# A change to a kernel

A Trainium2 kernel in raw Bass. Each change is traced through the code before it is run; then its result is given, and at the end why.

## The inputs

From the reference program:

~~~python
D_MODEL = 1024
BATCH = 1
SEQ = 256
DEPTH = 1
N_MIXERS = 4
HEAD_DIM = 64
N_Q_HEADS = D_MODEL // HEAD_DIM
N_KV_HEADS = 4
GQA_GROUP = N_Q_HEADS // N_KV_HEADS
ATTN_Q_DIM = N_Q_HEADS * HEAD_DIM
ATTN_KV_DIM = N_KV_HEADS * HEAD_DIM
ATTN_IN_DIM = ATTN_Q_DIM + 2 * ATTN_KV_DIM
SWA_WINDOW = 128
SWA_BLOCK = 128
MOBA_BLOCK = 256
MOBA_TOP_K = 3
MOBA_Q_CHUNK = 64
GLA_HEADS = 4
GLA_KEY_DIM = D_MODEL // (2 * GLA_HEADS)
GLA_VAL_DIM = D_MODEL // GLA_HEADS
GLA_GATE_RANK = 16
GLA_GATE_TEMP = 16.0
GLA_IN_DIM = 2 * GLA_HEADS * GLA_KEY_DIM + 2 * GLA_HEADS * GLA_VAL_DIM + GLA_GATE_RANK
HGRN_EXPAND = 128
HGRN_HEADS = D_MODEL // HGRN_EXPAND
HGRN_KEY_DIM = HGRN_EXPAND
HGRN_VAL_DIM = D_MODEL // HGRN_HEADS
HGRN_IN_DIM = 4 * D_MODEL
LIN_CHUNK = 64
D_FF = ((8 * D_MODEL + 3 * 256 - 1) // (3 * 256)) * 256
RMS_EPS = 1e-6
DEPTH_2 = 2
N_EVEN = (DEPTH_2 + 1) // 2
N_ODD = DEPTH_2 // 2
A_WIDTH = D_MODEL // 2
A_HEADS = 4
A_HEAD_DIM = A_WIDTH // A_HEADS
C_NOPE = 64
def setup_inputs(seed=0):
    out = dict(first_inputs(seed))
    for name, value in second_inputs(seed + 1).items():
        if name != "x":
            out[name + "_2"] = value
    return out
def setup_inputs(seed=0):
    import zlib
    import numpy as np
    out = dict(_drawn_inputs(seed))
    spreads = {}
    factors = {'norm_mix': 3.932,
     'norm_ffn': 3.049,
     'ab_norm_2': 3.131,
     'ab_head_g_2': 8.0,
     'ab_v_g_2': 6.694,
     'ab_bs_2': 6.406,
     'c_norm_2': 8.0,
     'c_q_g_2': 8.0,
     'c_kv_g_2': 8.0,
     'ffn_norm_2': 2.67,
     'final_norm_2': 2.84}
    for name, (base, spread) in spreads.items():
        noise = np.random.default_rng([zlib.crc32(name.encode()), seed]).standard_normal(out[name].shape)
        drawn = base * np.exp(spread * noise) if base else spread * noise
        out[name] = __import__('jax').numpy.asarray(drawn.astype(out[name].dtype))
    for name, factor in factors.items():
        out[name] = (out[name] * factor).astype(out[name].dtype)
    return out
~~~

## The kernel

This version passes the check below. Parts that the changes do not touch are left out, as marked.

~~~python
import math
from contextlib import ExitStack
import concourse.bass as bass
from concourse import mybir
F32 = mybir.dt.float32
F32R = mybir.dt.float32r
I32 = mybir.dt.int32
ALU = mybir.AluOpType
ACT = mybir.ActivationFunctionType
AX = mybir.AxisListType.X
P = 128
SEQ = 256
NT = SEQ // P
DM = 1024
KT = DM // P
EPS = 1e-6
NQH, NKV, HD = 16, 4, 64
SWA_COLS = P + 2 * P
BIG = 3.0e38
FF1 = 2816
FF2 = 4096
CW = 256
N1 = FF1 // CW
N2 = FF2 // CW
AH, AD = 4, 128
AW = AH * AD
BG = 4
CONV = 5
CH, CN, CR, CV = 16, 64, 32, 64
CD = CN + CR
QL, KVL = 384, 256
# ... lines 32 to 37 left out
SLOTS = 4
SLOT = 2048
class Chunk:
    def __init__(self, index, slot, use, prev, shape):
        self.index, self.slot, self.use, self.prev, self.shape = index, slot, use, prev, shape
def weight_schedule():
    uses = {s: [] for s in range(SLOTS)}
    count = [0]
    cycle = list(range(SLOTS))
    at = [0]
    sched = {}
    def add(phase, shape, slot=None):
        if slot is None:
            slot = cycle[at[0] % SLOTS]
            at[0] += 1
        c = count[0]
        count[0] += 1
        prev = uses[slot][-1] if uses[slot] else None
        sched.setdefault(phase, []).append(Chunk(c, slot, len(uses[slot]), prev, shape))
        uses[slot].append(c)
# ... lines 58 to 61 left out
    up, spare, gate, down = [cycle[(at[0] + i) % SLOTS] for i in range(SLOTS)]
    add("ffn1", (KT, CW), up)
    add("ffn1", (KT, CW), spare)
    for _ in range(N1 - 2):
        add("ffn1", (KT, CW), gate)
        add("ffn1", (2, DM), down)
        add("ffn1", (KT, CW), up)
    add("ffn1", (KT, CW), gate)
# ... lines 70 to 79 stand in the diff
        add(phase, (KT, CW))
        add(phase, (KT, CW))
        for _ in range(N2 - 2):
            add(phase, (2, DM))
            add(phase, (KT, CW))
# ... lines 85 to 87 left out
    for n in (KVL + CR, KVL + CR, QL, QL):
        add("c_in", (KT // 2, n))
    for _ in range(2):
        add("c_ukv", (KVL // P, DM))
    for _ in range(QUADS):
        add("c_uq", (QL // P, 4 * CD))
# ... lines 94 to 102 stand in the diff
        def sb(name, shape, dt=F32):
            return ctx.enter_context(nc.sbuf_tensor(name, shape, dt))
        w_raw = [sb(f"w_raw{s}", [P, SLOT]) for s in range(SLOTS)]
        w_hi = [sb(f"w_hi{s}", [P, SLOT], F32R) for s in range(SLOTS)]
        w_lo = [sb(f"w_lo{s}", [P, SLOT], F32R) for s in range(SLOTS)]
        def view(ring, ch):
            k, n = ch.shape
            return ring[ch.slot][:, 0:k * n].rearrange("p (k n) -> p k n", k=k)
        x_res = sb("x_res", [P, NT, DM])
        x_norm = sb("x_norm", [P, NT, DM])
        xT_hi = sb("xT_hi", [P, NT, KT, P], F32R)
        xT_lo = sb("xT_lo", [P, NT, KT, P], F32R)
        gain = sb("gain", [P, 2, DM])
        ff_hi = [sb(f"ff_hi{i}", [P, 2, SEQ], F32R) for i in range(2)]
        ff_lo = [sb(f"ff_lo{i}", [P, 2, SEQ], F32R) for i in range(2)]
        ident = sb("ident", [P, P])
# ... lines 119 to 127 left out
        ssq = sb("ssq", [P, NT, 2])
# ... lines 129 to 132 left out
        minus_half = sb("minus_half", [P, 16])
        one = sb("one", [AH, 1])
        sinks = sb("sinks", [P, NQH])
        pcols = sb("pcols", [P, 48])
# ... lines 137 to 145 left out
        used = [0]
        def take(parts, *shape):
            n = math.prod(shape)
            a = arena[0:parts, used[0]:used[0] + n]
            used[0] += n
            assert used[0] <= ARENA, used[0]
            if len(shape) == 1:
                return a
            names = "abcd"[:len(shape)]
            return a.rearrange(f"p ({' '.join(names)}) -> p {' '.join(names)}",
                               **{names[i]: shape[i] for i in range(len(shape))})
        ff_act = take(P, 2, SEQ)
        ff_h = take(P, 2, SEQ)
        squares = take(P, NT, DM)
        used[0] = 0
# ... lines 161 to 173 left out
        swa_R = take(P, SEQ)
# ... lines 175 to 177 left out
        used[0] = 0
        PADW = SEQ + CONV - 1
        ab_pad = take(P, 8, PADW)
        ab_cv = take(P, 8, SEQ)
        ab_v1 = take(P, NT, AH, AD + 1)
        ab_u = take(P, BG, SEQ)
        ab_vb = take(P, NT, BG * P)
        ab_sig = take(P, AH, SEQ)
        ab_e = take(P, 2, 2, SWA_COLS)
        num_at = used[0]
# ... lines 188 to 190 left out
        ab_ms = take(P, 8)
        ab_rs = take(P, 8)
        ab_t = take(P, NT, 4, AH)
# ... lines 194 to 199 stand in the diff
        g_B = take(AH, 2, SEQ)
        g_M = take(AH, 2, SEQ)
        g4 = x_norm[0:AH, 0, :].rearrange("p (k t) -> p k t", k=4)
        g_am = x_norm[0:AH, 1, :].rearrange("p (k t) -> p k t", k=4)
        g_nM = x_norm[0:AH, 0, 0:2 * SEQ].rearrange("p (d t) -> p d t", d=2)
        used[0] = 0
# ... lines 206 to 226 left out
        used[0] = pT_at
# ... lines 228 to 233 left out
        psum = ctx.enter_context(nc.psum_tensor("bank", [P, 8, 512], F32))
        bank = [psum[:, i] for i in range(8)]
        S = {n: ctx.enter_context(nc.semaphore(n)) for n in (
            "hi_done lo_done mm_done acc_done head_loaded head_hi head_lo x0_loaded x1_loaded sinks_loaded small_loaded ws_loaded pos_loaded "
# ... lines 238 to 245 stand in the diff
            "g_raw_ready g4_loaded g_abs_ready g_ln_ready g_rows_ready g_cols_psum g_cols_ready g_em_ready "
            "qk_padded conv_begun conv_ready qk_ready v1_ready u_ready vb_ready sig_ready "
# ... lines 248 to 254 left out
        ).split()}
        loaded = [ctx.enter_context(nc.semaphore(f"slot{s}_loaded")) for s in range(SLOTS)]
        block = ctx.enter_context(nc.Block())
# ... lines 258 to 264 stand in the diff
        LAT_COLS = (slice(0, QL), slice(QL, QL + KVL))
        LAT_TILES = (slice(0, 3), slice(3, 5))
        LAT_BANK = (1, 0, 3, 2)
        V_BANK = ((4, 6), (5, 4))
        K_BANK = ((3, 1), (5, 0))
# ... lines 270 to 287 stand in the diff
        def quarter_bank(q):
            return bank[q][:, 0:2 * P]
# ... lines 290 to 319 left out
        def _(sp):
# ... lines 321 to 364 left out
            with sp.Fori(0, N1 - 3) as it:
                load(c[5], gu[:, :, it + 2], it, 3)
                load(c[6], dn[:, it + 1], it, 3)
                load(c[7], gu[:, :, it + (N1 + 2)], it, 3)
            load(c[-4], gu[:, :, N1 - 1])
            load(c[-3], gu[:, :, 2 * N1 - 1])
            load(c[-2], dn[:, N1 - 2])
# ... lines 372 to 378 stand in the diff
            for i, ch in zip(AB_OUT_ORDER, sched["ab_out"]):
                load(ch, w[:, i])
# ... lines 381 to 394 left out
            for i, ch in enumerate(sched["c_in"]):
                at, half = ((QL, KVL + CR), (0, QL))[i // 2], slice(4 * (i % 2), 4 * (i % 2) + 4)
# ... lines 397 to 414 left out
        def _(pool):
            chain = [0]
            def step(ins):
                chain[0] += 1
                ins.then_inc(S["pool_chain"], 1)
                pool.wait_ge(S["pool_chain"], chain[0])
# ... lines 421 to 423 left out
            def norm(*order):
                for n, t in order:
                    pool.wait_ge(S["ssq_ready"], half_turn(n, t, 1))
                    step(pool.tensor_scalar(mean_sq[:, t:t + 1], ssq[:, t, 0:1], ssq[:, t, 1:2], EPS, ALU.add, ALU.add))
                    pool.tensor_tensor(rstd[:, t:t + 1], mean_sq[:, t:t + 1], minus_half[:, 0:1],
                                       ALU.pow).then_inc(S["rstd_ready"], 1)
# ... lines 430 to 441 left out
            last.then_inc(S["consts_ready"], 1)
            norm((0, 0), (0, 1))
            pool.wait_ge(S["rstd_ready"], NT)
            pool.tensor_copy(swa_rb, rstd[:].unsqueeze(2).broadcast_to([P, NT, P])).then_inc(S["swa_rb_ready"], 1)
            def next_gain(n):
                pool.wait_ge(S["xn_ready"], xn_turn(n, 1, 1))
                pool.wait_ge(S["gain_loaded"], 16 * (n + 1))
# ... lines 449 to 453 left out
            for at, sign, op in ((0, -1, ALU.is_ge), (P, 1, ALU.is_gt), (2 * P, -1, ALU.is_ge)):
                d = dist[:, at:at + P]
                ins = pool.affine_select(out=d, in_=d, compare_op=op, fill=BIG, base=0,
                                         pattern=[[sign, P]], channel_multiplier=-sign)
                ins.then_inc(S["dist_step"], 1)
            pool.wait_ge(S["gain_loaded"], 16)
# ... lines 460 to 468 stand in the diff
            def masks(h):
                pool.wait_ge(S["e_exp"], 4 * (h + 1))
# ... lines 471 to 475 left out
            def group_rstd(sumsq, ready, count=1, at=slice(0, 8)):
                pool.wait_ge(S[sumsq], count)
                step(pool.tensor_scalar(ab_ms[:, at], ab_ss[:, at], 1.0 / P, EPS, ALU.mult, ALU.add))
                pool.tensor_tensor(ab_rs[:, at], ab_ms[:, at], minus_half[:, at], ALU.pow).then_inc(S[ready], 1)
# ... lines 480 to 507 left out
        def _(act):
            chain = [0]
            def step(ins):
                chain[0] += 1
                ins.then_inc(S["act_chain"], 1)
                act.wait_ge(S["act_chain"], chain[0])
            act.dma_start(gain_rows[:], t_in["norm_mix"][0].rearrange("(k c) -> k c", c=P)).then_inc(S["gain_rows_loaded"], 16)
            split = [0]
            def high(ch, it=0, stride=0):
                act.wait_ge(loaded[ch.slot], 16 * (ch.use + 1) + it * (16 if stride else 0))
                if ch.prev is not None:
                    act.wait_ge(S["mm_done"], ch.prev + 1 + it * stride)
                act.activation(view(w_hi, ch), view(w_raw, ch), ACT.Copy).then_inc(S["hi_done"], 1)
            def high_half(ch, half):
                if half == 0:
                    act.wait_ge(loaded[ch.slot], 16 * (ch.use + 1))
                    act.wait_ge(S["mm_done"], ch.prev + 1)
                ins = act.activation(view(w_hi, ch)[:, half], view(w_raw, ch)[:, half], ACT.Copy)
                if half:
                    ins.then_inc(S["hi_done"], 1)
            def high_upto(index):
                while split[0] < min(index, n_chunks):
                    high(order[split[0]])
                    split[0] += 1
            def sum_squares(n, t, js=(0, 1)):
                for j in js:
                    if n == 0:
# ... lines 535 to 545 stand in the diff
                for half in halves:
                    act.wait_ge(S["t_psum"], 4 * n + 2 * t + half + 1)
                    act.activation(xT_hi[:, t, 4 * half:4 * half + 4, :].rearrange("p k c -> p (k c)"),
                                   bank[2 * t + half][:], ACT.Copy).then_inc(S["xTh_ready"], 1)
            def enter(use, n, early, then):
                sum_squares(n, 0)
                transposed_high(use, 0, (0,))
                sum_squares(n, 1, (0,))
                transposed_high(use, 0, (1,))
                sum_squares(n, 1, (1,))
                high_upto(early)
                transposed_high(use, 1)
                high_upto(then)
# ... lines 559 to 563 left out
            def scaled_high(t, q):
                act.wait_ge(*quarter("head_t", "t_psum", t, q))
                for i in range(2):
                    k = 2 * q + i
                    last = act.activation(xT_hi[:, t, k, :], quarter_bank(q)[:, i * P:(i + 1) * P], ACT.Copy,
                                          scale=gain_cols[:, k:k + 1])
                last.then_inc(quarter("head_xh", "xTh_ready", t, q)[0], 1)
# ... lines 571 to 594 left out
            def swa_probabilities(g):
                act.wait_ge(S["swa_nmax"], g + 1)
                for j in range(4):
                    h = 4 * g + j
                    for t, (a, b) in enumerate(SWA_PARTS):
                        s = swa_s[:, g % 2, j, a:b]
                        act.activation(s, s, ACT.Exp, bias=swa_nm[:, t, h:h + 1],
                                       accum_out=swa_sum[:, t, h:h + 1]).then_inc(S["swa_probs"], 1)
# ... lines 603 to 656 left out
            silu_gate(c[-7], N1 - 2)
            high(c[-4])
            hidden_high(N1 - 2)
# ... lines 660 to 713 stand in the diff
                act.wait_ge(S["mm_done"], ch.index + 1)
                act.activation(ab_u[:, 2 * i:2 * i + 2, :], pairs(9 + i), ACT.Gelu_apprx_tanh).then_inc(S["u_ready"], 1)
            def output_gate(i):
                ch = c[11 + i]
                act.wait_ge(S["mm_done"], ch.index + 1)
                act.activation(ab_sig[:, 2 * i:2 * i + 2, :], pairs(11 + i), ACT.Sigmoid).then_inc(S["sig_ready"], 1)
            def decay_weights(h):
                act.wait_ge(S["nM_psum"], h + 1)
                b = bank[h % 2]
                for d, t, src, at in ((0, 0, 0, 0), (0, 1, P, 2 * P), (1, 0, SEQ, 0), (1, 1, SEQ, P)):
                    n = SEQ if (d, t) in ((0, 0), (1, 1)) else P
                    act.activation(ab_e[:, h % 2, d, at:at + n], b[:, src:src + n], ACT.Exp,
                                   bias=ab_t[:, t, d, h:h + 1]).then_inc(S["e_exp"], 1)
            def numerators(h):
                for d in range(2):
                    act.wait_ge(S["num_psum"], 2 * h + d + 1)
                    act.activation(ab_num[:, d, h], bank[4 + d][:, 0:2 * (AD + 1)].rearrange("p (t v) -> p t v", t=NT),
                                   ACT.Copy).then_inc(S["num_ready"], 1)
# ... lines 732 to 808 left out
            def latent_squares(i):
# ... lines 810 to 817 left out
                act.activation(x_norm[:, t, a], bank[4 + 2 * t + 1 - j][:, 0:a.stop - a.start], ACT.Square,
                               scale=(QL, KVL)[j] ** -0.5, accum_out=c_ss[:, t, j:j + 1]).then_inc(S["c_ssq"], 1)
# ... lines 820 to 878 left out
            def probabilities(p):
# ... lines 880 to 882 left out
                for e in range(2):
                    h = 2 * p + e
                    for t in range(NT):
                        at = slice(t * SEQ, (t + 1) * SEQ)
                        act.activation(c_p[:, p % 2, e, at], bank[score_bank(p, e)][:, at], ACT.Exp, scale=-1.0,
                                       bias=c_nm[:, p, e, t:t + 1], accum_out=c_sum[:, t, h:h + 1]).then_inc(S["c_probs"], 1)
# ... lines 889 to 917 left out
        def _(dve):
            chain = [0]
            def step(ins):
                chain[0] += 1
                ins.then_inc(S["dve_chain"], 1)
                dve.wait_ge(S["dve_chain"], chain[0])
            dve.memset(warm, 0.0).then_inc(S["warm_ready"], 1)
            split = [0]
# ... lines 926 to 929 left out
            def low_half(ch, half):
                if half == 0:
                    dve.wait_ge(S["hi_done"], ch.index + 1)
                ins = dve.tensor_tensor(view(w_lo, ch)[:, half], view(w_raw, ch)[:, half],
# ... lines 934 to 936 left out
            def low_upto(index):
                while split[0] < min(index, n_chunks):
                    low(order[split[0]])
                    split[0] += 1
            def normalise(n, t, dst):
                dve.wait_ge(S["gain_loaded"], 16 * n)
                dve.wait_ge(S["rstd_ready"], rstd_turn[n, t])
                for d in HALF_D:
                    dve.scalar_tensor_tensor(out=dst[:, t, d], in0=x_res[:, t, d], scalar=rstd[:, t:t + 1],
                                             in1=gain[:, n % 2, d], op0=ALU.mult, op1=ALU.mult).then_inc(S["xn_ready"], 1)
            def transposed_low(n, t, halves=(0, 1)):
                for half in halves:
                    dve.wait_ge(S["xTh_ready"], 4 * n + 2 * t + half + 1)
                    k = slice(4 * half, 4 * half + 4)
                    dve.tensor_tensor(xT_lo[:, t, k, :].rearrange("p k c -> p (k c)"), bank[2 * t + half][:],
                                      xT_hi[:, t, k, :].rearrange("p k c -> p (k c)").bitcast(F32),
                                      ALU.subtract).then_inc(S["xTl_ready"], 1)
            def add_residual(n, t, js=(0, 1)):
                for j in js:
                    d = HALF_D[j]
                    if (t, j) == (1, 1):
# ... lines 958 to 964 stand in the diff
                        ins = dve.tensor_tensor(x_res[:, t, d], x_res[:, t, d], bank[4 + 2 * t + j][:], ALU.add)
                    ins.then_inc(S["resid_ready"], 1)
            def enter(use, n, early, then):
                add_residual(n, 0)
                normalise(n, 0, x_norm)
                add_residual(n, 1, (0,))
                transposed_low(use, 0, (0,))
                add_residual(n, 1, (1,))
                transposed_low(use, 0, (1,))
                normalise(n, 1, x_norm)
                low_upto(early)
                transposed_low(use, 1)
                low_upto(then)
            def gained(n, t, j):
                d = HALF_D[j]
                dve.wait_ge(S["gain_loaded"], 16 * n)
                dve.wait_ge(S["resid_ready"], 4 * additions[n] + 2 * t + j + 1)
                dve.tensor_tensor(x_norm[:, t, d], x_res[:, t, d], gain[:, n % 2, d], ALU.mult).then_inc(S["xn_ready"], 1)
# ... lines 983 to 1030 left out
            dve.wait_ge(S["gain_cols_psum"], 1)
            dve.tensor_copy(gain_cols[:], bank[6][:, 0:KT]).then_inc(S["gain_cols_ready"], 1)
            dve.wait_ge(S["gain_cols_ready"], 1)
# ... lines 1034 to 1043 left out
            split[0] = 2
            dve.wait_ge(S["consts_ready"], 1)
            for a in range(2):
                dve.tensor_copy(swap.rearrange("p (j a i) -> p j a i", a=2, i=HALF)[:, :, a],
# ... lines 1048 to 1055 stand in the diff
            for half in range(2):
                h = slice(64 * half, 64 * half + 64)
                R = swa_R[h, :].unsqueeze(1).broadcast_to([64, 2, SEQ])
# ... lines 1059 to 1061 left out
            def queries(i):
                dve.wait_ge(S["mm_done"], c[2 + i].index + 1)
                dve.scalar_tensor_tensor(out=swa_qT[:, 2 * i:2 * i + 2, :],
                                         in0=bank[(6, 7, 4, 5)[i]][:].rearrange("p (a b) -> p a b", a=2), scalar=HD ** -0.5,
                                         in1=swa_R.unsqueeze(1).broadcast_to([P, 2, SEQ]),
                                         op0=ALU.mult, op1=ALU.mult).then_inc(S["swa_q_ready"], 1)
# ... lines 1068 to 1070 left out
            dve.tensor_copy(pcols[:], bank[0][:, 0:48]).then_inc(S["params_ready"], 1)
# ... lines 1072 to 1139 left out
            def first_hidden_low(high, count, ready):
                dve.wait_ge(S[high], count)
                dve.tensor_tensor(ff_lo[0][:], bank[2][:].rearrange("p (a b) -> p a b", a=2),
                                  ff_hi[0][:].bitcast(F32), ALU.subtract).then_inc(S[ready], 1)
            enter(1, 1, 0, c[3].index + 1)
            dve.wait_ge(S["ff1_sg"], 1)
            dve.wait_ge(S["mm_done"], c[1].index + 1)
            dve.tensor_tensor(ff_h[:], ff_act[:], bank[1][:].rearrange("p (a b) -> p a b", a=2),
                              ALU.mult).then_inc(S["ff1_h"], 1)
# ... lines 1149 to 1154 left out
            with dve.Fori(0, N1 - 4) as it:
                low(c[8], it, 3)
                low(c[9], it, 3)
# ... lines 1158 to 1184 stand in the diff
                taps = [j for j in range(CONV) if j != CONV // 2]
                for j in taps:
                    for f in (2 * i, 2 * i + 1):
                        ins = dve.scalar_tensor_tensor(out=ab_cv[:, f], in0=ab_pad[:, f, j:j + SEQ],
                                                       scalar=pcols[:, 8 * j + f:8 * j + f + 1], in1=ab_cv[:, f],
                                                       op0=ALU.mult, op1=ALU.add)
                    if j != taps[-1]:
# ... lines 1192 to 1203 stand in the diff
                                              op0=ALU.min, op1=ALU.subtract))
                ways = (slice(None), slice(None, None, -1))
                for d, w in enumerate(ways):
                    last = dve.tensor_tensor_scan(g_B[:, d, w], one[:].broadcast_to([AH, SEQ]), g_w[:, d, w], 0.0, ALU.mult, ALU.add)
                step(last)
                step(dve.tensor_tensor(g_am[:, 0:2], g4[:, 0:4:2, :], g_B, ALU.subtract))
                for d, w in enumerate(ways):
                    last = dve.tensor_tensor_scan(g_M[:, d, w], g_am[:, d, w], g_am[:, d, w], 0.0, ALU.max, ALU.max)
# ... lines 1212 to 1225 stand in the diff
            step(dve.tensor_tensor(ab_sq[:], vb, vb, ALU.mult))
            dve.tensor_reduce(ab_ss[:], ab_sq[:], axis=AX, op=ALU.add).then_inc(S["vb_sumsq"], 1)
            def weighted_scores(h):
# ... lines 1229 to 1236 left out
            def full_low(j):
                dve.wait_ge(S["ab_hi"], j + 1)
                k = ab_slot[j]
                dve.tensor_tensor(xT_lo[:, :, k, :], ab_cv[:, j, :].rearrange("p (t c) -> p t c", t=NT),
                                  xT_hi[:, :, k, :].bitcast(F32), ALU.subtract).then_inc(S["ab_lo"], 1)
# ... lines 1242 to 1311 left out
            full_low(6)
            full_low(7)
# ... lines 1314 to 1319 stand in the diff
                dve.tensor_tensor(ff_h[:], ff_act[:], ff_act[:], ALU.mult).then_inc(S["ff2_h"], 1)
                dve.wait_ge(S["ff2_h"], N2 * f + i + 1 + 2 * it)
                dve.wait_ge(S["ff2_hi"], N2 * f + i + 1 + 2 * it)
                dve.tensor_tensor(ff_lo[buf][:], ff_h[:], ff_hi[buf][:].bitcast(F32), ALU.subtract).then_inc(S["ff2_lo"], 1)
            def squared_relu(f, after):
                c = sched[ffn_phases[f]]
                dve.wait_ge(S["ff2_relu"], N2 * f + 1)
                dve.tensor_tensor(ff_h[:], ff_act[:], ff_act[:], ALU.mult).then_inc(S["ff2_h"], 1)
# ... lines 1328 to 1511 left out
        def _(pe):
            def product(out, sh, sl, mh, ml, first, last):
                pe.matmul(out, sh, mh, start=first, stop=False)
                pe.matmul(out, sh, ml, start=False, stop=False)
                return pe.matmul(out, sl, mh, start=False, stop=last)
            def arrived(ch, it=0, stride=0):
                pe.wait_ge(S["lo_done"], ch.index + 1 + it * stride)
# ... lines 1519 to 1567 left out
            def transpose_tile(t, n=None, halves=(0, 1)):
                for half in halves:
                    if n is not None:
                        pe.wait_ge(S["xn_ready"], xn_turn(n, t, half))
                    for k in range(4):
                        kk = 4 * half + k
                        last = pe.transpose(bank[2 * t + half][:, k * P:(k + 1) * P],
                                            x_norm[:, t, kk * P:(kk + 1) * P], ident[:])
                    last.then_inc(S["t_psum"], 1)
# ... lines 1577 to 1605 left out
            def halves(b):
                return [bank[b][:, t * CW:(t + 1) * CW] for t in range(NT)]
            def by_tile(ch, dst, **more):
                def visit(t, low_count=None, at=()):
                    if t == 0:
                        arrived(ch)
                    token_major(ch, dst, ts=(t,), low_count=low_count, at=at, **more)
                return visit
# ... lines 1614 to 1651 left out
            def token_factors():
                pe.wait_ge(S["swa_rb_ready"], 1)
                for t in range(NT):
                    last = pe.transpose(bank[2][:, t * P:(t + 1) * P], swa_rb[:, t, :], ident[:])
                last.then_inc(S["swa_R_psum"], 1)
# ... lines 1657 to 1715 left out
            def swa_operand(g):
                pe.wait_ge(S["swa_o_ready"], 2 * (g + 1))
                for t in range(NT):
                    for k in range(2):
                        at = (2 * t + k) * P
                        kk = 2 * g + k
# ... lines 1722 to 1746 left out
            def down(ch, i, it=0, buf=0, **more):
                arrived(ch, it, 3)
                pe.wait_ge(S["ff1_lo"], i + 1 + it)
                accumulate(ch, lambda t, k: ff_hi[buf][:, k, t * P:(t + 1) * P],
                           lambda t, k: ff_lo[buf][:, k, t * P:(t + 1) * P], **more)
            def gate(ch, i, it=0, **more):
# ... lines 1753 to 1765 left out
            gate(c[-4], N1 - 1)
            arrived(c[-3])
            pe.wait_ge(S["ff1_h"], N1 - 1)
            feature_major(c[-3], bank[1])
# ... lines 1770 to 1791 stand in the diff
                            last = pe.transpose(bank[1][:, at:at + 4], g_am[:, k, t * P:(t + 1) * P], ident[0:AH, 0:AH])
# ... lines 1793 to 1799 stand in the diff
                    pe.wait_ge(S["e_exp"], 4 * (h - 1))
                pe.matmul(bank[h % 2][:], sel[:, h, :], g_nM.rearrange("p d t -> p (d t)"),
                          start=True, stop=True).then_inc(S["nM_psum"], 1)
            def scores_T(h):
                if h == 0:
                    pe.wait_ge(S["qk_ready"], 1)
                    pe.wait_ge(S["v1_ready"], 2)
# ... lines 1807 to 1827 left out
            def spatial_mixing():
                pe.wait_ge(S["vn_ready"], 1)
                pe.wait_ge(S["u_ready"], 2)
                for g in range(BG):
                    for n in range(NT):
                        at = (g % 2) * SEQ + n * P
                        last = pe.matmul(bank[6 + g // 2][:, at:at + P], ab_vb[:, n, g * P:(g + 1) * P], wsT[:, g, :],
# ... lines 1835 to 1840 stand in the diff
            projection(10)
            scores_T(0)
# ... lines 1843 to 1904 left out
            def entry(part):
                def visit(t, low_count=None, at=()):
                    for i in range(2):
# ... lines 1908 to 1912 left out
                        hi, lo = view(w_hi, ch), view(w_lo, ch)
# ... lines 1914 to 1938 left out
            def values(i, t):
# ... lines 1940 to 1942 left out
                hi, lo = value_part(w_hi, ch), value_part(w_lo, ch)
# ... lines 1944 to 2107 left out
~~~

## The check

Each version is built for the chip and then run in the instruction-level simulator with its race detector on. The run must end, and the outputs must be finite and agree with the reference within bounds. A version can fail by a data race, a semaphore race, a deadlock, NaN or inf, wrong values, a read of memory that it has not written, or a refusal by the build. The simulator fills memory that was never written with NaN and refuses most reads of bytes that still belong to an earlier tile.

## Change 1, to the kernel above

~~~diff
--- before.py
+++ after.py
@@ -70,10 +70,12 @@
     add("ffn1", (KT, CW), up)
     add("ffn1", (2, DM), down)
     add("ffn1", (2, DM), spare)
-    cycle[:] = gate, up, down, spare
+    cycle[:] = gate, up, spare, down
     at[0] = 0
     for i in range(13):
-        add("ab_in", (KT, 16 if i == 2 else CW))
+        if i == 3:
+            at[0] += 1
+        add("ab_in", (KT, 16 if i == 4 else CW))
     for _ in range(4):
         add("ab_out", (2, DM))
     def squared_relu(phase):
@@ -94,9 +96,9 @@
     for _ in range(4):
         add("c_out", (2, DM))
     squared_relu("ffn2b")
-    return sched, count[0]
+    return sched, count[0], down
 def build(nc, t_in, out):
-    sched, n_chunks = weight_schedule()
+    sched, n_chunks, plain_slot = weight_schedule()
     order = [c for phase in sched.values() for c in phase]
     ctx = ExitStack()
     with ctx:
@@ -194,6 +196,22 @@
         ab_em = take(P, 2, NT, AH)
         ab_rd = take(P, 2, AH, NT)
         ab_dd = take(P, 2, AH, NT)
+        ab_R = take(P, SEQ)
+        ab_diag = take(P, NT, P)
+        ab_ones = take(P, P)
+        ab_ssq = take(P, NT, 2)
+        ab_var = take(P, NT)
+        ab_ev = take(P, NT)
+        ab_r2 = take(P, NT)
+        ab_m = take(P, NT)
+        ab_me = take(P, NT)
+        ab_rc = take(P, NT)
+        uT_hi = w_hi[plain_slot][:].rearrange("p (t k c) -> p t k c", t=NT, k=KT)
+        uT_lo = w_lo[plain_slot][:].rearrange("p (t k c) -> p t k c", t=NT, k=KT)
+        used[0] = 5168
+        both_gains = take(P, DM)
+        used[0] = num_at
+        ab_junk = take(P, NT, DM)
         used[0] = num_at
         g_raw = take(16, SEQ)
         g_w = take(AH, 2, SEQ)
@@ -238,8 +256,9 @@
             "gain_loaded cgain_loaded consts_ready dist_step "
             "resid_ready ssq_ready rstd_ready xn_ready t_psum xTh_ready xTl_ready "
             "params_psum params_ready wsT_psum wsT_ready rope_angle rope_ready "
-            "act_chain dve_chain pool_chain warm_ready gain_rows_loaded gain_cols_psum gain_cols_ready "
-            "head1_loaded head2_loaded head_t head_xh head_xl swa_rb_ready swa_R_psum swa_R_ready swap_ready "
+            "act_chain dve_chain pool_chain ab_uh ab_ul ab_r2_ready ab_rc_ready ab_diag_ready ab_R_psum ab_scaled "
+            "warm_ready gain_rows_loaded gain_cols_psum gain_cols_ready "
+            "head1_loaded head2_loaded head_t head_xh head_xl swa_rb_ready swa_R_psum swap_ready "
             "ff1_sg ff1_h ff1_t ff1_hi ff1_lo ff2_t ff2_relu ff2_h ff2_hi ff2_lo "
             "swa_q_ready swa_k_ready swa_v_ready swa_scores swa_biased swa_nmax swa_probs swa_pt_psum "
             "swa_pt_ready swa_o_psum swa_o_ready swa_oT_psum swa_oh_ready swa_ol_ready "
@@ -258,7 +277,7 @@
         ffn_phases = ("ffn2a", "ffn2b")
         AB_OUT_ORDER = (2, 3, 0, 1)
         ab_slot = (4, 5, 6, 7, 0, 1, 2, 3)
-        AB_BANK = (4, 5, 0, 1, 6, 7, 2, 3, 0, 6, 7, 6, 7)
+        AB_BANK = (4, 5, 6, 7, 0, 1, 2, 3, 4, 6, 7, 6, 7)
         phase_of_norm = {1: "swa_out", 2: "ffn1", 4: "ab_out", 5: "ffn2a", 6: "c_out", 7: "ffn2b"}
         additions = {n: i for i, n in enumerate(phase_of_norm)}
         LATENTS = ((0, 1), (0, 0), (1, 1), (1, 0))
@@ -270,18 +289,18 @@
         QN_BANK = (6, 7, 3, 0)
         QR_BANK = (2, 1)
         SWAP_BANK = (5, 2)
-        norm_order = ([(n, t) for n in (0, 1) for t in range(NT)] + [(2, 0), (3, 0), (2, 1), (3, 1)]
-                      + [(n, t) for n in (4, 5, 6, 7) for t in range(NT)])
+        norm_order = [(n, t) for n in range(8) for t in range(NT)]
+        xn_order = [(n, t) for n in (0, 1, 3, 2, 4, 5, 6, 7) for t in range(NT)]
         turn = {nt: i + 1 for i, nt in enumerate(norm_order)}
         DEFERRED = (4, 6)
-        UNSCALED = (4, 5, 6)
+        UNSCALED = (2, 3, 4, 5, 6)
         rstd_turn = {nt: i + 1 for i, nt in enumerate(nt for nt in norm_order if nt[0] not in UNSCALED)}
         SWA_PT_BANK = ((2, 2, 2), (2, 2, 2), (2, 2, 2), (2, 0, 1))
         HALF_D = (slice(0, DM // 2), slice(DM // 2, DM))
         def half_turn(n, t, j):
             return 2 * turn[n, t] - 1 + j
         def xn_turn(n, t, j):
-            return half_turn(n, t, j) - 2 * NT
+            return 2 * xn_order.index((n, t)) + 1 + j - 2 * NT
         def quarter(first, second, t, q):
             i = 4 * t + q
             return S[(first, second)[i % 2]], i // 2 + 1
@@ -372,7 +391,8 @@
             load(c[-1], dn[:, N1 - 1])
             w = t_in["ab_w_in_2"][0]
             uv = 4 * AW + 16
-            at = [i * CW for i in (4, 5)] + [4 * AW] + [i * CW for i in range(4)] + [uv + i * CW for i in (2, 3, 0, 1)] + [3 * AW, 3 * AW + CW]
+            at = ([i * CW for i in (4, 5)] + [uv + i * CW for i in (2, 3)] + [4 * AW] + [i * CW for i in range(4)]
+                  + [uv + i * CW for i in (0, 1)] + [3 * AW, 3 * AW + CW])
             for a, ch in zip(at, sched["ab_in"]):
                 load(ch, cols(w, a, ch.shape[1]))
             w = by_rows(t_in["ab_w_out_2"][0])
@@ -460,9 +480,20 @@
             load_gain(2)
             norm((1, 0), (1, 1))
             next_gain(1)
-            norm((2, 0), (3, 0), (2, 1), (3, 1))
+            pool.memset(ab_ones, 1.0).then_inc(S["consts_ready"], 1)
+            for t in range(NT):
+                pool.wait_ge(S["ssq_ready"], half_turn(2, t, 1))
+                step(pool.tensor_scalar(ab_var[:, t:t + 1], ssq[:, t, 0:1], ssq[:, t, 1:2], EPS, ALU.add, ALU.add))
+                step(pool.tensor_scalar(ab_ev[:, t:t + 1], ab_var[:, t:t + 1], EPS, 0.0, ALU.mult, ALU.add))
+                pool.tensor_tensor(ab_r2[:, t:t + 1], ab_var[:, t:t + 1], minus_half[:, 0:1], ALU.pow).then_inc(S["ab_r2_ready"], 1)
+            for t in range(NT):
+                pool.wait_ge(S["ssq_ready"], half_turn(3, t, 1))
+                step(pool.tensor_scalar(ab_m[:, t:t + 1], ab_ssq[:, t, 0:1], ab_ssq[:, t, 1:2], 0.0, ALU.add, ALU.add))
+                step(pool.tensor_scalar(ab_me[:, t:t + 1], ab_m[:, t:t + 1], ab_ev[:, t:t + 1], 0.0, ALU.add, ALU.add))
+                pool.tensor_tensor(ab_rc[:, t:t + 1], ab_me[:, t:t + 1], minus_half[:, 0:1], ALU.pow).then_inc(S["ab_rc_ready"], 1)
             next_gain(2)
             next_gain(3)
+            pool.wait_ge(S["mm_done"], sched["ab_in"][3].index + 1)
             pool.memset(ab_pad[:, :, 0:2], 0.0)
             pool.memset(ab_pad[:, :, 2 + SEQ:PADW], 0.0)
             pool.memset(ab_v1[:, :, :, AD:AD + 1], 1.0).then_inc(S["pads_ready"], 1)
@@ -535,11 +566,14 @@
                         act.wait_ge(S[("x0_loaded", "x1_loaded")[t]], 16)
                     elif n == 3:
                         act.wait_ge(S["xn_ready"], xn_turn(2, t, j))
+                        act.activation(squares[:, t, HALF_D[j]], x_res[:, t, HALF_D[j]], ACT.Square, scale=DM ** -0.5,
+                                       accum_out=ab_ssq[:, t, j:j + 1]).then_inc(S["ssq_ready"], 1)
+                        continue
                     else:
                         act.wait_ge(S["resid_ready"], 4 * additions[n] + 2 * t + j + 1)
                     if turn[n, t] > 1 and j == 0:
                         act.wait_ge(S["ssq_ready"], half_turn(n, t, 0) - 1)
-                    aside = squares[:, t, HALF_D[j]] if n in UNSCALED else x_norm[:, t, HALF_D[j]]
+                    aside = (ab_junk if n == 2 else squares if n in UNSCALED else x_norm)[:, t, HALF_D[j]]
                     act.activation(aside, x_res[:, t, HALF_D[j]], ACT.Square, scale=DM ** -0.5,
                                    accum_out=ssq[:, t, j:j + 1]).then_inc(S["ssq_ready"], 1)
             def transposed_high(n, t, halves=(0, 1)):
@@ -660,54 +694,81 @@
             for ch in c[-3:]:
                 high(ch)
             silu_gate(c[-4], N1 - 1)
+            split[0] = c[-1].index + 1
+            high_upto(c[-1].index + 2)
             hidden_high(N1 - 1, buf=1)
-            split[0] = c[-1].index + 1
-            high_upto(c[-1].index + 1 + 2)
-            sum_squares(2, 0)
-            sum_squares(3, 0)
-            sum_squares(2, 1)
-            transposed_high(2, 0)
-            sum_squares(3, 1)
             c = sched["ab_in"]
-            high_upto(c[2].index + 1)
-            transposed_high(2, 1)
-            high_upto(c[0].index + SLOTS)
-            for i in range(2):
+            def plain_high(t):
+                for half in range(2):
+                    act.wait_ge(S["t_psum"], 4 * 2 + 2 * t + half + 1)
+                    act.activation(uT_hi[:, t, 4 * half:4 * half + 4, :].rearrange("p k c -> p (k c)"),
+                                   bank[2 * t + half][:], ACT.Copy).then_inc(S["ab_uh"], 1)
+            def scaled_high(t, half):
+                act.wait_ge(S["ab_scaled"], 2 * t + half + 1)
+                act.activation(xT_hi[:, t, 4 * half:4 * half + 4, :].rearrange("p k c -> p (k c)"),
+                               bank[2 * t + half][:], ACT.Copy).then_inc(S["xTh_ready"], 1)
+            def mixing_values(i):
                 ch = c[i]
                 act.wait_ge(S["mm_done"], ch.index + 1)
                 for t in range(NT):
                     last = act.activation(ab_v1[:, t, 2 * i:2 * i + 2, 0:AD],
-                                          bank[AB_BANK[i]][:, t * 256:t * 256 + 256].rearrange("p (a b) -> p a b", a=2), ACT.Copy)
+                                          bank[AB_BANK[i]][:, t * 256:t * 256 + 256].rearrange("p (a b) -> p a b", a=2),
+                                          ACT.Copy, scale=ab_rc[:, t:t + 1])
                 last.then_inc(S["v1_ready"], 1)
-                high_upto(ch.index + 1 + SLOTS)
+            def spatial_values(i):
+                ch = c[2 + i]
+                act.wait_ge(S["mm_done"], ch.index + 1)
+                for t in range(NT):
+                    last = act.activation(ab_vb[:, t, i * CW:(i + 1) * CW], bank[AB_BANK[2 + i]][:, t * CW:(t + 1) * CW],
+                                          ACT.Gelu_apprx_tanh, scale=ab_rc[:, t:t + 1])
+                last.then_inc(S["vb_ready"], 1)
+            def token_factors():
+                act.wait_ge(S["ab_rc_ready"], NT)
+                for t in range(NT):
+                    last = act.activation(ab_diag[:, t], ident[:], ACT.Copy, scale=ab_rc[:, t:t + 1])
+                last.then_inc(S["ab_diag_ready"], 1)
+            high_upto(c[1].index + 1)
+            plain_high(0)
+            sum_squares(2, 0)
+            sum_squares(2, 1)
+            plain_high(1)
+            sum_squares(3, 0)
+            sum_squares(3, 1)
+            high_upto(c[2].index + 1)
+            token_factors()
+            mixing_values(0)
+            high_upto(c[3].index + 1)
+            mixing_values(1)
+            high_upto(c[4].index + 1)
+            for t in range(NT):
+                for half in range(2):
+                    scaled_high(t, half)
+            high_upto(c[5].index + 1)
+            spatial_values(0)
+            high_upto(c[6].index + 1)
             act.wait_ge(S["small_loaded"], 64)
-            act.wait_ge(S["mm_done"], c[2].index + 1)
+            act.wait_ge(S["mm_done"], c[4].index + 1)
             act.activation(g_raw, bank[0][0:16, 0:SEQ], ACT.Identity, bias=gate_b[:]).then_inc(S["g_raw_ready"], 1)
             act.wait_ge(S["g_raw_ready"], 1)
             for k in range(4):
                 act.dma_start(g4[:, k, :], g_raw[4 * k:4 * k + 4, :]).then_inc(S["g4_loaded"], 16)
             act.wait_ge(S["pads_ready"], 1)
             act.wait_ge(S["params_ready"], 1)
-            high_upto(c[2].index + 1 + SLOTS)
+            high_upto(c[7].index + 1)
+            spatial_values(1)
+            act.wait_ge(S["g_abs_ready"], 1)
+            step(act.activation(g_w, g_w, ACT.Exp))
+            act.activation(g_w, g_w, ACT.Ln, bias=1.0).then_inc(S["g_ln_ready"], 1)
             def pairs(i):
                 return bank[AB_BANK[i]][:].rearrange("p (a b) -> p a b", a=2)
             for i in range(4):
-                ch = c[3 + i]
+                ch = c[5 + i]
                 act.wait_ge(S["mm_done"], ch.index + 1)
-                act.activation(ab_pad[:, 2 * i:2 * i + 2, 2:2 + SEQ], pairs(3 + i), ACT.Copy).then_inc(S["qk_padded"], 1)
+                act.activation(ab_pad[:, 2 * i:2 * i + 2, 2:2 + SEQ], pairs(5 + i), ACT.Copy).then_inc(S["qk_padded"], 1)
                 for f in range(2):
                     j = 8 * (CONV // 2) + 2 * i + f
-                    last = act.activation(ab_cv[:, 2 * i + f], pairs(3 + i)[:, f], ACT.Copy, scale=pcols[:, j:j + 1])
+                    last = act.activation(ab_cv[:, 2 * i + f], pairs(5 + i)[:, f], ACT.Copy, scale=pcols[:, j:j + 1])
                 last.then_inc(S["conv_begun"], 1)
-                high_upto(ch.index + 1 + SLOTS)
-                if i == 1:
-                    act.wait_ge(S["g_abs_ready"], 1)
-                    step(act.activation(g_w, g_w, ACT.Exp))
-                    act.activation(g_w, g_w, ACT.Ln, bias=1.0).then_inc(S["g_ln_ready"], 1)
-            for i in range(2):
-                ch = c[7 + i]
-                act.wait_ge(S["mm_done"], ch.index + 1)
-                act.activation(ab_vb[:, :, i * CW:(i + 1) * CW], pairs(7 + i), ACT.Gelu_apprx_tanh).then_inc(S["vb_ready"], 1)
                 high_upto(ch.index + 1 + SLOTS)
             def gating_u(i):
                 ch = c[9 + i]
@@ -958,7 +1019,10 @@
                         dve.wait_ge(S["mm_done"], sched[phase_of_norm[n]][-1].index + 1)
                     else:
                         dve.wait_ge(S["acc_done"], 3 * additions[n] + 2 * t + j + 1)
-                    if n - 1 in DEFERRED:
+                    if n == 4:
+                        ins = dve.scalar_tensor_tensor(out=x_res[:, t, d], in0=x_res[:, t, d], scalar=ab_r2[:, t:t + 1],
+                                                       in1=bank[4 + 2 * t + j][:], op0=ALU.mult, op1=ALU.add)
+                    elif n - 1 in DEFERRED:
                         ins = dve.scalar_tensor_tensor(out=x_res[:, t, d], in0=bank[4 + 2 * t + j][:], scalar=rsq[:, t:t + 1],
                                                        in1=x_res[:, t, d], op0=ALU.mult, op1=ALU.add)
                     else:
@@ -1048,8 +1112,7 @@
                                 ident.rearrange("p (j a i) -> p j a i", a=2, i=HALF)[:, :, 1 - a]).then_inc(S["swap_ready"], 1)
             low_upto(SLOTS)
             dve.wait_ge(S["swa_R_psum"], 1)
-            dve.tensor_copy(swa_R, bank[2][:, 0:SEQ]).then_inc(S["swa_R_ready"], 1)
-            dve.wait_ge(S["swa_R_ready"], 1)
+            step(dve.tensor_copy(swa_R, bank[2][:, 0:SEQ]))
             dve.wait_ge(S["mm_done"], c[1].index + 1)
             k_ps = bank[4][:].rearrange("p (f t) -> p f t", f=2)
             k_dst = swa_kT.rearrange("p (f r) t -> p f r t", r=2)
@@ -1158,27 +1221,60 @@
                 hidden(c[7], 2, it)
                 low(c[10], it, 3)
             low(c[-4])
+            dve.wait_ge(S["gain_loaded"], 16 * 3)
+            step(dve.tensor_tensor(both_gains, gain[:, 0], gain[:, 1], ALU.mult))
             hidden(c[-5], N1 - 2)
             for ch in c[-3:]:
                 low(ch)
+            split[0] = c[-1].index + 1
+            low_upto(c[-1].index + 2)
             hidden(c[-3], N1 - 1, buf=1)
-            split[0] = c[-1].index + 1
-            low_upto(c[-1].index + 1 + 1)
             c = sched["ab_in"]
-            add_residual(2, 0)
+            def both_gained(t, j):
+                d = HALF_D[j]
+                dve.wait_ge(S["resid_ready"], 4 * additions[2] + 2 * t + j + 1)
+                dve.tensor_tensor(x_norm[:, t, d], x_res[:, t, d], both_gains[:, d], ALU.mult).then_inc(S["xn_ready"], 1)
+            def first_gained(t, j):
+                d = HALF_D[j]
+                dve.wait_ge(S["ssq_ready"], half_turn(2, t, j))
+                dve.tensor_tensor(x_res[:, t, d], x_res[:, t, d], gain[:, 0, d], ALU.mult).then_inc(S["xn_ready"], 1)
+            def plain_low(t, halves=(0, 1)):
+                for half in halves:
+                    dve.wait_ge(S["ab_uh"], 2 * t + half + 1)
+                    k = slice(4 * half, 4 * half + 4)
+                    dve.tensor_tensor(uT_lo[:, t, k, :].rearrange("p k c -> p (k c)"), bank[2 * t + half][:],
+                                      uT_hi[:, t, k, :].rearrange("p k c -> p (k c)").bitcast(F32),
+                                      ALU.subtract).then_inc(S["ab_ul"], 1)
+            def scaled(t, half):
+                b = bank[2 * t + half][:].rearrange("p (k c) -> p k c", c=P)
+                R = ab_R[:, t * P:(t + 1) * P].unsqueeze(1).broadcast_to([P, 4, P])
+                dve.tensor_tensor(b, b, R, ALU.mult).then_inc(S["ab_scaled"], 1)
+            for j in range(2):
+                add_residual(2, 0, (j,))
+                both_gained(0, j)
             low_upto(c[1].index + 1)
-            normalise(2, 0, x_res)
-            add_residual(2, 1)
-            normalise(3, 0, x_norm)
-            normalise(2, 1, x_res)
-            transposed_low(2, 0)
-            normalise(3, 1, x_norm)
-            low_upto(c[2].index + 1)
+            plain_low(0)
+            for j in range(2):
+                add_residual(2, 1, (j,))
+                both_gained(1, j)
+            first_gained(0, 0)
+            plain_low(1, (0,))
+            first_gained(0, 1)
+            plain_low(1, (1,))
+            first_gained(1, 0)
+            first_gained(1, 1)
+            low_upto(c[4].index + 1)
+            dve.wait_ge(S["ab_R_psum"], 1)
+            step(dve.tensor_copy(ab_R, bank[4][:, 0:SEQ]))
+            scaled(0, 0)
+            scaled(0, 1)
+            transposed_low(2, 0, (0,))
+            scaled(1, 0)
+            transposed_low(2, 0, (1,))
+            scaled(1, 1)
             transposed_low(2, 1)
-            low_upto(c[0].index + SLOTS)
             dve.wait_ge(S["params_ready"], 1)
-            for ch in c[0:3]:
-                low_upto(ch.index + 1 + SLOTS)
+            low_upto(c[6].index + 1)
             def conv(i):
                 dve.wait_ge(S["qk_padded"], i + 1)
                 dve.wait_ge(S["conv_begun"], i + 1)
@@ -1192,12 +1288,11 @@
                         step(ins)
                     else:
                         ins.then_inc(S["conv_ready"], 1)
-            conv(0)
-            low_upto(c[3].index + 1 + SLOTS)
             dve.wait_ge(S["g4_loaded"], 64)
             forget = g4[:, 1:4:2, :]
             dve.scalar_tensor_tensor(out=g_w, in0=forget, scalar=-1.0, in1=forget, op0=ALU.mult,
                                      op1=ALU.min).then_inc(S["g_abs_ready"], 1)
+            low_upto(c[7].index + 1)
             def gate_rows():
                 dve.wait_ge(S["g_ln_ready"], 1)
                 step(dve.scalar_tensor_tensor(out=g_w, in0=g4[:, 1:4:2, :], scalar=0.0, in1=g_w,
@@ -1212,14 +1307,12 @@
                 step(last)
                 dve.tensor_tensor(g_am[:, 2:4], g_B, g_M, ALU.add)
                 dve.tensor_scalar(g_nM, g_M, -1.0, None, ALU.mult).then_inc(S["g_rows_ready"], 1)
-            for i in range(1, 4):
+            gate_rows()
+            for i in range(4):
                 conv(i)
-                low_upto(c[3 + i].index + 1 + SLOTS)
-                if i == 1:
-                    gate_rows()
+                low_upto(c[min(8 + i, 10)].index + 1)
             dve.wait_ge(S["g_cols_psum"], 1)
             dve.tensor_copy(ab_t.rearrange("p t k h -> p (t k h)"), bank[1][:, 0:32]).then_inc(S["g_cols_ready"], 1)
-            low_upto(c[7].index + 1 + SLOTS)
             low_upto(c[8].index + 1 + SLOTS)
             dve.wait_ge(S["vb_ready"], 2)
             vb = ab_vb.rearrange("p t (g c) -> p (t g) c", c=P)
@@ -1314,6 +1407,7 @@
             o = sched["ab_out"]
             low_upto(o[0].index + 1 + SLOTS)
             low_upto(o[1].index + 1 + SLOTS)
+            dve.wait_ge(S["ab_r2_ready"], NT)
             enter_deferred(3, 4, sched["ffn2a"][2].index + 1)
             def hidden2(f, i, buf, it=0):
                 dve.wait_ge(S["ff2_relu"], N2 * f + i + 1 + 2 * it)
@@ -1770,22 +1864,45 @@
             down(c[-2], N1 - 2, ts=(0,))
             down(c[-1], N1 - 1, buf=1, ts=(0,), end=True, phase_end=True)
             down(c[-2], N1 - 2, ts=(1,))
-            down(c[-1], N1 - 1, buf=1, ts=(1,), end=True, phase_end=True)
+            down(c[-1], N1 - 1, buf=1, ts=(1,), end=True, phase_end=True, norm=3)
             c = sched["ab_in"]
             def projection(i):
                 arrived(c[i])
-                if i in (7, 8):
-                    token_major(c[i], halves(AB_BANK[i]))
-                else:
-                    feature_major(c[i], bank[AB_BANK[i]])
-            enter(2, 3, [by_tile(c[i], halves(AB_BANK[i])) for i in range(2)])
-            for i in range(2, 9):
-                if i == 8:
-                    pe.wait_ge(S["g_raw_ready"], 1)
+                feature_major(c[i], bank[AB_BANK[i]])
+            def plain_visit(i, t, low_count=None, at=()):
+                if t == 0:
+                    arrived(c[i])
+                hi, lo = view(w_hi, c[i]), view(w_lo, c[i])
+                for k in range(KT):
+                    if low_count and k % 4 == 0:
+                        pe.wait_ge(S["ab_ul"], low_count + k // 4)
+                    for kk, action in at:
+                        if k == kk:
+                            action()
+                    last = product(bank[AB_BANK[i]][:, t * CW:(t + 1) * CW], uT_hi[:, t, k, :], uT_lo[:, t, k, :],
+                                   hi[:, k, :], lo[:, k, :], k == 0, k == KT - 1)
+                if t == NT - 1:
+                    last.then_inc(S["mm_done"], 1)
+            plain_visit(0, 0, low_count=1, at=((5, lambda: transpose_tile(1, 3, (0,))), (7, lambda: transpose_tile(1, 3, (1,)))))
+            plain_visit(0, 1, low_count=3)
+            plain_visit(1, 0)
+            plain_visit(1, 1)
+            plain_visit(2, 0)
+            pe.wait_ge(S["ab_diag_ready"], 1)
+            pe.wait_ge(S["consts_ready"], 4)
+            pe.wait_ge(S["v1_ready"], 1)
+            for t in range(NT):
+                last = pe.matmul(bank[4][:, t * P:(t + 1) * P], ab_ones, ab_diag[:, t, :], start=True, stop=True)
+            last.then_inc(S["ab_R_psum"], 1)
+            plain_visit(2, 1)
+            plain_visit(3, 0)
+            plain_visit(3, 1)
+            pe.wait_ge(S["xTl_ready"], 4 * 2 + 4)
+            for i in range(4, 9):
                 projection(i)
                 if i == 8:
                     pe.wait_ge(S["g_rows_ready"], 1)
-                    pe.wait_ge(S["qk_padded"], 1)
+                    pe.wait_ge(S["conv_begun"], 1)
                     for t in range(NT):
                         for k in range(4):
                             at = 16 * t + 4 * k
@@ -1793,7 +1910,7 @@
                     last.then_inc(S["g_cols_psum"], 1)
             def decay_rows(h):
                 if h == 0:
-                    pe.wait_ge(S["vb_ready"], 2)
+                    pe.wait_ge(S["g_raw_ready"], 1)
                 if h == 1:
                     pe.wait_ge(S["g_cols_ready"], 1)
                 if h >= 2:
@@ -1835,6 +1952,7 @@
                                          start=True, stop=True)
                 last.then_inc(S["sp_psum"], 1)
             pe.wait_ge(S["qk_padded"], 4)
+            pe.wait_ge(S["vb_ready"], 2)
             projection(9)
             decay_rows(0)
             decay_rows(1)
~~~

### Trace

1. Hunks in order.
- Schedule: cycle becomes gate, up, spare, down; one cycle position is skipped before `ab_in` chunk 3; `down` is returned as `plain_slot`.
- New arena tiles. `uT_hi`/`uT_lo` alias `w_hi[plain_slot]`/`w_lo[plain_slot]`. `both_gains` sits at 5168 and `ab_junk` at `num_at`.
- New semaphores `ab_uh` to `ab_scaled`; `swa_R_ready` is dropped.
- `AB_BANK`, `norm_order`, `xn_order`, `UNSCALED` and the turn functions change.
- SP: the load columns are reordered.
- Pool: `norm(2..3)` is replaced by the ab_var/ab_r2/ab_m/ab_rc chains and a ones memset; the pad memset gains a wait.
- ACT: `sum_squares` for n=2 and 3 changes; new `plain_high`, `scaled_high`, `mixing_values`, `spatial_values`, `token_factors`; new order of highs.
- DVE: n=4 residual with `ab_r2`, `both_gains`, `both_gained`, `first_gained`, `plain_low`, `scaled`, and reordered lows, gate rows and convolutions.
- PE: `plain_visit` for chunks 0 to 3, the ones-by-diagonal product, then `projection(4..8)` with changed waits.

2. Slots of `ab_in`. at=0: c0 gate, c1 up, c2 spare, leaving at=3. At i=3 the skip gives at=4, so c3 is gate, c4 up, c5 spare, c6 down. Then c7 gate, c8 up, c9 spare, c10 down, c11 gate, c12 up. The 16-column chunk is now i=4, and the SP list has `[4*AW]` at position 4, which agrees.

3. Chunk `prev` values. `prev = uses[slot][-1]`, so c3.prev=c0, c4.prev=c1, c5.prev=c2. c2.prev is ffn1 `c[-1]` (spare). c6.prev is ffn1 `c[-2]` (down), because the skip leaves the down slot without a chunk between them.

4. May `plain_high(0)` write `w_hi[down]` while ffn1 `c[-2]` is still being read? It waits for `t_psum`. The transposes come with `down(c[-1], ..., ts=(1,), norm=3)`, issued after both passes of `c[-2]`. The TensorE page of the Trainium skill says matmuls start and end in program order, so `t_psum` implies those reads ended. `uT_lo` is written after `ab_uh`, so it follows too.

5. How long does uT live? `plain_visit(i, t)` reads `uT_hi[:, t, k, :]` and `uT_lo[:, t, k, :]` for i=0 to 3. The last read is in `plain_visit(3, 1)`, whose last matmul raises `mm_done` to c3.index+1. View sizes agree: 2·8·128 = 2048 = SLOT.

6. Who next writes `w_hi[down]`? ACT does, in `high(c6)`, called by `high_upto(c[6].index + 1)` straight after `spatial_values(0)`. The printed `high` waits for `loaded[ch.slot]` and `mm_done >= ch.prev + 1`. By step 3 that second wait is for ffn1 `c[-2]`, long met. Does an earlier ACT wait cover c3?
- `high(c3)`: mm_done for c0.
- `mixing_values(1)`: mm_done for c1. `high(c4)`: c1.
- `scaled_high`: `ab_scaled`, which DVE raises after `ab_R_psum`. PE issues that product between `plain_visit(2, 0)` and `plain_visit(2, 1)`.
- `high(c5)`: c2. `spatial_values(0)`: `c[2].index + 1`.
The strongest is mm_done for c2. The wait for c4, at `g_raw`, comes after `high(c6)`.

7. Could another path close it? The DVE path into `ab_scaled` passes `low_upto(c[4].index + 1)`. Low of c4 needs hi of c4, which needs only c1, so nothing there depends on the c3 product. The `loaded[down]` wait of c6 concerns the raw buffer. SP's `load` body is not printed; a raw-buffer wait for c6 would concern its own slot, and uT occupies only the hi and lo rings. c5's load precedes it, with c2 as previous user. Only Pool has `pool.wait_ge(S["mm_done"], sched["ab_in"][3].index + 1)`, and ACT reaches `pads_ready` only after `high(c6)`.

8. Timing by hand. After mm_done for c2, PE still runs `plain_visit(3, 0)` and `(3, 1)`: 2·8·3 = 48 matmuls of 256 columns. ACT needs `high(c5)`, which waits for c2 too, and two 256-column activations for `spatial_values(0)`, and then writes 2048 columns into `w_hi[down]`. If ACT has drained its earlier work, the write falls inside chunk 3's reads. Even if it were late, no semaphore orders the two. `w_lo[down]` is exposed likewise by `low_upto(c[6].index + 1)`, whose body is partly left out; the high side suffices.

9. Does something fail before that? PSUM: c0 writes bank 4 after `ab_ul`, which DVE raises after `add_residual(2, 0)` has read banks 4 and 5. c2 in bank 6 follows `low_count=3`, after the tile 1 residual. The ones product in bank 4 waits for `v1_ready` 1, so ACT's read of c0 has ended. `scaled` rewrites banks 0 to 3 after `plain_low`, which waited for ACT's `ab_uh`. c4 to c7 use banks 0 to 3 after `xTl_ready` 12. c8 reuses bank 4 once `ab_R` has been copied.

10. xn turns: `xn_order` gives (3,0) index 4, turns 5 and 6, then (3,1) turns 7 and 8, then n=2 turns 9 to 12. DVE issues both_gained for tiles 0 and 1, then first_gained, so the counts agree. Gains: `next_gain(2)` waits for turn 12, past the last `gain[:, 0]` read.

11. Arena: pad 2080, cv 4128, v1 5160, u 6184, vb 7208. `both_gains` covers 5168 to 6192, overlapping u and the first 8 columns of vb. Those are written after c2 or later, by which time DVE's `both_gained(1, 1)` has led to the tile 1 transposes. The junk tile holds 2048 columns at `num_at`; g_raw follows on the same ACT queue after many waits.

12. Deadlock: c3's high needs c0, c4's needs c1, c5's needs c2; PE's `ab_diag_ready` needs `ab_rc`, which needs the squares of `first_gained`, none of which needs chunk 2. `gate_rows` needs c4 and `g_ln_ready`, reached before PE's `g_rows_ready` wait at i=8. No cycle shows. `consts_ready` 4 depends on left-out increments.

13. Weighing: the write of `w_hi[down]` by `high(c6)` against chunk 3's reads of `uT_hi` has no ordering on any schedule. Wrong values could follow from the overwrite, but the race is met first. The forecast is that the race detector reports a data race on that weight slot.

Verdict before the run: it fails with a data race (chance of passing: 7 in 100).

### Result

The version failed with a data race.

~~~text
RaceCondition: Single-core race (core 0)
WRITE(w_hi1) without proper synchronization with prior op READ(w_hi1) which is PE instruction #2064, but this WRITE is only synchronized with PE instructions through #2062.
Prior Instruction I-3772 :  PE Matmult out=[dt.float32@bank_set+3584:[[4096, 128], [1, 256]]] in=[dt.float32r@w_lo0_set:[[2048, 128], [1, 256]], dt.float32r@w_hi1_set:[[2048, 128], [1, 128]]] start_tensor_calc=False stop_tensor_calc=False tile_size=(128, 128) tile_position=(0, 0) 
Current Instruction I-837 : ACT Activation wait:S[mm_done]>=42 out=[dt.float32r@w_hi1_set:[[2048, 128], [1, 2048]]] in=[dt.float32@w_raw1_set:[[2048, 128], [1, 2048]], 0, 1, 0] func=ActivationFunctionType.Copy  update:S[hi_done]++1
~~~

## Trying a fix

Step 6 names this write. `w_hi1` is `uT_hi`; 42 is c6's `prev` wait, on `mm_done`. PE #2064 reads it into offset 3584, bank 7: chunk 3. ACT reaches only #2062. ACT must wait for chunk 3 before `high(c6)`; that likely orders c6's low too.

~~~diff
--- before.py
+++ after.py
@@ -746,4 +746,5 @@
             high_upto(c[5].index + 1)
             spatial_values(0)
+            act.wait_ge(S["mm_done"], c[3].index + 1)
             high_upto(c[6].index + 1)
             act.wait_ge(S["small_loaded"], 64)
~~~

Chunk 3 raises `mm_done` with its last read of `uT_hi` and `uT_lo`, so the write by `high(c6)` now follows all of them; the low of c6 likely follows through `hi_done`. Chunk 3 needs only highs, lows, `ab_diag_ready` and `v1_ready` that ACT and DVE issue earlier, so no cycle shows. The remaining risks are the count of 4 on `consts_ready`, left-out lines and a second fault hidden so far. A pass is likelier than not. Chance of passing: 77 in 100.

The patched version passed the check.

The run confirms that the wait removes the reported race and that `consts_ready` reaches 4 without deadlock; it was not run on a chip. The patch cures the fault, giving up the overlap of `high(c6)` with chunk 3. The forecast's "needs only highs, lows, `ab_diag_ready` and `v1_ready`" is false: PE also waits for `ab_ul`, `xn_ready` and Pool's `consts_ready`. Its `hi_done` remark guesses at `low`, whose lines are left out.

## Why change 1 failed

A write must be ordered after every earlier read of its bytes, under any name; this rule comes from the code and the message. Before the change these operands lay in `xT_hi` and `xT_lo`, and each ring slot's refill followed its recorded user. A chip could be harmed too: the Trainium skill's architecture page calls unsynchronised concurrent access to one memory by independent engines a real hazard (not run).

The trace in hindsight. Step 6 decided it, resting on step 3's `prev` for c6 and step 5's last uT read. Recounted, the slots of step 2, the xn turns 5 to 12 of step 10, the arena sums of step 11 and the 48 matmuls of step 8 hold.

Step 4 rested on the left-out handling of `norm=3`, step 7 on the unprinted `load` body and on `low`, step 8 on `low`, which is also left out, and step 12 on left-out `consts_ready` increments. Step 8's "whose body is partly left out" is false, since `low_upto` is printed whole. Step 7's "Only Pool has" is false as a list of the waits for chunk 3: ACT has two more, in `high(c7)` through its `prev` and in `spatial_values(1)`, but both come after `high(c6)`. The patched version settles that `consts_ready` reaches 4 and that no deadlock follows, since it differs from the failing version by the wait alone.

To carry over. When a buffer borrows a slot of a ring whose waits use a recorded previous user, find the last read under the borrowed name and check that the slot's next refill is ordered after it, by its own wait or through others, since the ring's own bookkeeping does not know of the borrower.
